# A change to a kernel

A Trainium2 kernel in raw Bass. Each change is traced through the code before it is run; then its result is given, and at the end why.

## The inputs

From the reference program:

~~~python
D_MODEL = 1024
BATCH = 1
SEQ = 256
DEPTH = 2
D_FF = 2816
NORM_EPS = 1e-6
HY_WIDTH = D_MODEL // 4
HY_ORDER = 2
HY_SHORT = 3
HY_BANDS = 16
HY_EMB = 1 + 2 * HY_BANDS
HY_FILTER_HIDDEN = 64
HY_FAST_DECAY_PCT = 0.3
HY_SLOW_DECAY_PCT = 1.5
HY_DECAY_TARGET = 1e-2
HY_DECAY_SHIFT = 0.0
HY_IN = (HY_ORDER + 1) * HY_WIDTH
MLA_HEADS = 4
MLA_QK_NOPE = 128
MLA_QK_ROPE = 64
MLA_V_HEAD = 128
MLA_Q_LORA = D_MODEL // 4
MLA_KV_LORA = D_MODEL // 8
MLA_WIDTH = MLA_HEADS * MLA_V_HEAD
ROPE_BASE = 10000.0
Q_BLOCK = 128
GLA_HEADS = 4
GLA_WIDTH = D_MODEL // 4
GLA_KEY = GLA_WIDTH // 2
GLA_DK = GLA_KEY // GLA_HEADS
GLA_DV = GLA_WIDTH // GLA_HEADS
GLA_GATE_RANK = 16
GLA_GATE_NORM = 16.0
GLA_CHUNK = 64
MIX_WIDTH = HY_WIDTH + MLA_WIDTH + GLA_WIDTH
IN_SPLITS = (HY_IN, MLA_Q_LORA, MLA_KV_LORA, MLA_QK_ROPE, GLA_KEY, GLA_KEY, GLA_WIDTH, GLA_GATE_RANK, GLA_GATE_RANK, GLA_WIDTH)
IN_WIDTH = sum(IN_SPLITS)
kernel_name = 'hybrid_hyena_mla_gla_macaron_encoder'
~~~

The reference program's inputs, by name, type and shape:

~~~text
x: float32 [1, 256, 1024]
ffn1_norm: float32 [2, 1024]
ffn1_w_gate: float32 [2, 1024, 2816]
ffn1_w_up: float32 [2, 1024, 2816]
ffn1_w_down: float32 [2, 2816, 1024]
mix_norm: float32 [2, 1024]
w_in: float32 [2, 1024, 2016]
hy_conv_w: float32 [2, 3, 768]
hy_conv_b: float32 [2, 768]
hy_filt_w1: float32 [2, 33, 64]
hy_filt_b1: float32 [2, 64]
hy_filt_freq1: float32 [2, 64]
hy_filt_w2: float32 [2, 64, 64]
hy_filt_b2: float32 [2, 64]
hy_filt_freq2: float32 [2, 64]
hy_filt_w3: float32 [2, 64, 1024]
hy_skip: float32 [2, 2, 256]
hy_out_norm: float32 [2, 256]
mla_q_norm: float32 [2, 256]
mla_w_uq: float32 [2, 256, 768]
mla_kv_norm: float32 [2, 128]
mla_w_ukv: float32 [2, 128, 1024]
mla_out_norm: float32 [2, 512]
gla_w_gate_fwd: float32 [2, 16, 128]
gla_b_gate_fwd: float32 [2, 128]
gla_w_gate_bwd: float32 [2, 16, 128]
gla_b_gate_bwd: float32 [2, 128]
gla_head_norm: float32 [2, 64]
w_out: float32 [2, 1024, 1024]
ffn2_norm: float32 [2, 1024]
ffn2_w_gate: float32 [2, 1024, 2816]
ffn2_w_up: float32 [2, 1024, 2816]
ffn2_w_down: float32 [2, 2816, 1024]
final_norm: float32 [1024]
~~~

## The kernel

This version passes the check below. Parts that the changes do not touch are left out, as marked.

~~~python
from contextlib import ExitStack
import math
import numpy as np
import concourse.bass as bass
from concourse import mybir
F32 = mybir.dt.float32
F32R = mybir.dt.float32r
U8 = mybir.dt.uint8
ACT = mybir.ActivationFunctionType
ALU = mybir.AluOpType
AX = mybir.AxisListType
P = 128
SEQ, D, FF, DEPTH = 256, 1024, 2816, 2
T = SEQ // P
KD = D // P
CH = FF // 256
RING = 3
SLOT = 4 * 512
FFN_SLOTS = 3 * CH
MIX = FFN_SLOTS
MIX_SLOTS = 15
FFN2 = MIX + MIX_SLOTS
SLOTS = FFN2 + FFN_SLOTS
S_G3, S_G2, S_G1, S_G4, S_UQN, S_UQR, S_UKV, S_WO = (MIX + n for n in (0, 2, 4, 6, 8, 9, 10, 11))
assert SLOTS % RING == 0 and CH % 2 == 1
HYW, HYE, HYF = 256, 33, 64
H, DN, DR, DV = 4, 128, 64, 128
GDK, GDV = 32, 64
LEVELS = 8
EPS = 1e-6
MLA_SCALE = float(DN + DR) ** -0.5
(C_G1, C_GM, C_G2, C_QN, C_KVN, C_GO, C_W0, C_W1, C_W2, C_CB, C_BG, C_FB1, C_FF1, C_FB2, C_FF2,
 NPAR) = np.cumsum([0, 8, 8, 8, 2, 1, 8, 6, 6, 6, 6, 2, 1, 1, 1, 1]).tolist()
I_D, I_CQ, I_M, I_H, I_G, I_EPS, I_POW, NCST = (128 + np.cumsum([0, 2, 4, 2, 2, 8, 8, 8])).tolist()
F_WIN, F_Z, F_W1, F_W2, F_W3, F_DFT, F_SKIP, NFIL = np.cumsum([0, 1024, 256, 64, 64, 1024, 768, 512]).tolist()
T_SS, T_R, T_S4, T_R4, T_SM, T_RM, T_SH, T_RH, T_S8, T_R8, T_MX, T_RS, T_RR, NST = np.cumsum(
    [0, 4, 2, 4, 4, 2, 2, 2, 2, 8, 8, 8, 8, 8]).tolist()
TWO_PI_A, TWO_PI_B = 6.28125, 2029.0 / 2 ** 20
# ... lines 39 to 49 stand in the diff
    def at(self, l, v=1):
        return l * self.per + v
def pos(n):
    return (n + 1) % RING
def build(nc, x_d, w_d, par_d, cst_d, fil_d, gate_d, dft_d, rope_d, mask_d, fin_d, out_d):
    with ExitStack() as ctx:
        def sb(name, shape, dt=F32):
            return ctx.enter_context(nc.sbuf_tensor(name, shape, dt))
        def mark(name, per):
            return Mark(ctx.enter_context(nc.semaphore(name)), per)
        raw = [sb(f"w_raw{i}", [P, 4, 512]) for i in range(RING)]
        WH = [sb(f"w_high{i}", [P, 4, 512], F32R) for i in range(RING)]
        WL = [sb(f"w_low{i}", [P, 4, 512], F32R) for i in range(RING)]
        x = sb("x", [P, T, D])
        xn = sb("x_normed", [P, T, D])
        XH = sb("xT_high", [P, KD, SEQ], F32R)
        XL = sb("xT_low", [P, KD, SEQ], F32R)
        sg = sb("silu_gate", [P, 2, SEQ])
        hid = sb("hidden", [P, 2, SEQ])
# ... lines 69 to 71 left out
        diag = sb("diag_rstd", [P, T, P])
# ... lines 73 to 75 left out
        par = sb("par", [P, NPAR])
        cst = sb("constants", [P, NCST])
        ident = cst[:, 0:P]
        st = sb("statistics", [P, NST])
# ... lines 80 to 83 left out
        wg = sb("gate_weights", [P, 2, P])
# ... lines 85 to 104 left out
        AD = view(H, T, P)
        AC = view(H, T, P)
        Y = view(4, SEQ)
        TT = view(4, SEQ)
        filter_cols = cols[0]
        KR = view(SEQ)
        QK = view(2, SEQ)
        G = view(4, SEQ)
        Z = scratch[:, cols[0]:cols[0] + 4 * SEQ].rearrange("p (a b c) -> p a b c", a=2, b=2)
        QKL = [view(2, SEQ), view(2, SEQ)]
        VG, RG = view(T, 256), view(T, 256)
        C = view(4, SEQ)
# ... lines 117 to 120 left out
        at = NFIL
# ... lines 122 to 127 left out
        PS = ctx.enter_context(nc.psum_tensor("psum", [P, 8, 512], F32))
        s_in0, s_in1, s_cst, s_in = (mark(n, 0) for n in ("x_first_half", "x_second_half", "params_landed", "constants_landed"))
        landed = [mark(f"slot_landed{i}", SLOTS // RING * 16) for i in range(RING)]
        s_hi, s_lo, s_used = mark("slot_high", SLOTS), mark("slot_low", SLOTS), mark("slot_used", SLOTS)
# ... lines 132 to 139 stand in the diff
        f_mm, f_arg, f_sin = mark("filter_mm", 2), mark("sine_argument", 2), mark("sine", 2)
# ... lines 141 to 143 left out
        g_qk, g_in, g_z, g_az = mark("gla_qk", 1), mark("gate_in", 1), mark("gate_mm", 1), mark("gate_logits", 1)
        g_ln, g_g0 = mark("gate_log", 1), mark("gate_exponents", 1)
        g_e, g_lq, g_gu = mark("level_exp", LEVELS), mark("level_qk", LEVELS), mark("level_exponents", LEVELS - 1)
        g_ls, g_la = mark("level_scores", LEVELS + 1), mark("level_scores_kept", LEVELS + 1)
        g_vr = mark("gla_vr", 2)
        g_o, g_sq, g_s8, g_r8, g_y, g_r = (mark(n, 1) for n in ("gla_out", "gla_squares", "gla_sums", "gla_rstd", "gla_y", "gla_silu"))
# ... lines 150 to 154 left out
        a_o, a_oe = mark("attended", 2), mark("attended_scaled", 2)
        a_sq, a_r, a_y = mark("mla_squares", 2), mark("mla_rstd", 1), mark("mla_y", 1)
        h_u, h_pr, h_y, h_inv, h_z = (mark(n, 2) for n in ("hy_dft", "hy_products", "hy_spectrum", "hy_inverse", "hy_gated"))
        h_sq, h_r, h_yy = mark("hy_squares", 2), mark("hy_rstd", 1), mark("hy_y", 1)
        s_step = {n: mark(f"step_{n}", 0) for n in ("pe", "pool", "dve")}
        chain = {n: mark(f"order_{n}", LINKS[n]) for n in LINKS}
# ... lines 161 to 163 left out
            def link(l, ins):
                linked[name] += 1
                ins.then_inc(chain[name].sem, 1)
                e.wait_ge(chain[name].sem, chain[name].at(l, linked[name]))
            return link
        def hold(e, name):
            e.sem_inc(s_step[name].sem, 1)
        def used(l, n):
            return s_used.at(l, n + RING + 1)
        block = ctx.enter_context(nc.Block())
        @block.sync
        def _(e):
            def fetch(n, p):
                src = w_d[bass.ds(n, 1), :, :].rearrange("s p n -> (s p) n")
                e.dma_start(raw[p][:].rearrange("p a b -> p (a b)"), src).then_inc(landed[p].sem, 16)
            def stream(first, last):
                with e.Fori(first, last) as i:
# ... lines 181 to 197 stand in the diff
            e.wait_ge(s_out.sem, T * 16)
        @block.gpsimd
        def _(e):
# ... lines 201 to 203 left out
            def rstd(l, m, v, src, dst, inv, n, done):
                e.wait_ge(m.sem, m.at(l, v))
                a, b = st[:, src:src + n], st[:, dst:dst + n]
                link(l, e.tensor_tensor(b, a, cst[:, inv:inv + n], ALU.mult))
# ... lines 208 to 219 stand in the diff
                g = [G[:, n, :].rearrange("p (a w b) -> p a w b", w=2, b=B) for n in range(4)]
# ... lines 221 to 229 left out
            with e.Fori(0, DEPTH) as l:
# ... lines 231 to 251 left out
                e.tensor_tensor(xn[:, :, 768:1024], TT[:, 0:2, :], TT[:, 2:4, :], ALU.add).then_inc(a_qr.sem, 1)
                levels(l, 0)
                e.wait_ge(h_pr.sem, h_pr.at(l, 2))
# ... lines 255 to 289 stand in the diff
                e.wait_ge(s_used.sem, l * SLOTS + n + 1)
                e.activation(WH[p][:], raw[p][:], ACT.Copy).then_inc(s_hi.sem, 1)
# ... lines 292 to 298 stand in the diff
            def turned_high(l, j, g, bank, tiles, col):
                e.wait_ge(s_tr.sem, s_tr.at(l, 4 * j + g + 1))
                for n, k in enumerate(tiles):
# ... lines 302 to 309 stand in the diff
                    turned_high(l, turn, g, g, (2 * g, 2 * g + 1), col)
            def silu(l, q, f, pr, slot):
                e.wait_ge(s_used.sem, used(l, slot))
# ... lines 313 to 346 left out
            def copy(dst, src, m=None, **kw):
                r = e.activation(dst, src, ACT.Copy, **kw)
                if m is not None:
                    r.then_inc(m.sem, 1)
# ... lines 351 to 369 left out
            def probs(l, s):
                e.wait_ge(a_mx.sem, a_mx.at(l, s + 1))
                if s:
                    e.wait_ge(a_pt.sem, a_pt.at(l, s))
                for h in range(H):
                    c = T_MX + 4 * s + h
                    r = e.activation(PE_[:, h, :], PS[:, 4 + h // 2, (h % 2) * SEQ:(h % 2 + 1) * SEQ], ACT.Exp,
                                     scale=MLA_SCALE, bias=st[:, c:c + 1], accum_out=st[:, T_RS + 4 * s + h:T_RS + 4 * s + h + 1])
                r.then_inc(a_p.sem, 1)
            def probs_turned(l, s):
                e.wait_ge(a_pt.sem, a_pt.at(l, s + 1))
# ... lines 381 to 392 stand in the diff
                r.then_inc(q_ss.sem, 1)
                hi(l, S_G1); hi(l, S_G1 + 1)
                e.wait_ge(s_used.sem, used(l, S_G2 + 1))
# ... lines 396 to 399 left out
                for n in range(2):
# ... lines 401 to 406 stand in the diff
                    e.wait_ge(k_mm.sem, k_mm.at(l, n + 1))
# ... lines 408 to 438 left out
                e.wait_ge(a_qtr.sem, a_qtr.at(l))
# ... lines 440 to 479 stand in the diff
            def lo(l, n, p=None):
                p = pos(n) if p is None else p
                e.wait_ge(s_hi.sem, s_hi.at(l, n + 1))
                e.tensor_tensor(WL[p][:], raw[p][:], WH[p][:].bitcast(F32), ALU.subtract).then_inc(s_lo.sem, 1)
            def turned_low(l, j, g, bank, tiles, col):
                e.wait_ge(s_xh.sem, s_xh.at(l, 4 * j + g + 1))
                for n, k in enumerate(tiles):
# ... lines 487 to 498 stand in the diff
                e.wait_ge(s_silu.sem, s_silu.at(l, 2 * q + f + 1))
                e.tensor_tensor(hid[:, f, :], sg[:, f, :], PS[:, 4 + 2 * pr + f, SEQ:2 * SEQ], ALU.mult).then_inc(s_h.sem, 1)
# ... lines 501 to 513 stand in the diff
                e.wait_ge(f_mm.sem, f_mm.at(l, n + 1))
# ... lines 515 to 518 left out
                for c in (TWO_PI_A, TWO_PI_B, TWO_PI_C):
# ... lines 520 to 527 stand in the diff
                    q = f * CH + (c - 1)
# ... lines 529 to 547 left out
                ht_low(l, q, 1, pr)
# ... lines 549 to 555 stand in the diff
                                               in1=C[:, dst, 1:SEQ], op0=ALU.mult, op1=ALU.add))
                e.scalar_tensor_tensor(out=C[:, dst, 0:SEQ - 1], in0=PS[:, bank, 1:SEQ], scalar=par[:, C_W2 + tile:C_W2 + tile + 1],
                                       in1=C[:, dst, 0:SEQ - 1], op0=ALU.mult, op1=ALU.add).then_inc(c_conv.sem, 1)
            def level_qk(l, b):
                e.wait_ge(g_e.sem, g_e.at(l, b + 1))
# ... lines 561 to 574 stand in the diff
                link(l, e.tensor_reduce(st[:, c:c + 4], PS[:, 4:6, :].rearrange("p b (h k) -> p (b h) k", h=2), AX.X, ALU.max))
                e.tensor_scalar(st[:, c:c + 4], st[:, c:c + 4], -MLA_SCALE, None, ALU.mult).then_inc(a_mx.sem, 1)
            def attended(l, s):
                e.wait_ge(a_o.sem, a_o.at(l, s + 1))
                a, b = T_RS + 4 * s, T_RR + 4 * s
                link(l, e.reciprocal(st[:, b:b + 4], st[:, a:a + 4]))
                r = st[:, b:b + 4]
                r = bass.AP(r.tensor, r.offset, [r.ap[0], [1, H], [0, DV]])
                e.tensor_tensor(xn[:, s, 256:768].rearrange("p (h d) -> p h d", h=H), PS[:, 4, :].rearrange("p (h d) -> p h d", h=H),
                                r, ALU.mult).then_inc(a_oe.sem, 1)
# ... lines 585 to 596 left out
            def gated(l, o, b):
                e.wait_ge(h_inv.sem, h_inv.at(l, o + 1))
                dst = NV[:, 0] if o == 0 else xn[:, :, 0:256]
                e.tensor_tensor(dst, PS[:, b, :].rearrange("p (t n) -> p t n", t=T), NV[:, 1 + o], ALU.mult).then_inc(h_z.sem, 1)
# ... lines 601 to 604 left out
            e.wait_ge(s_cst.sem, 48)
            with e.Fori(0, DEPTH) as l:
                ffn(l, 0, 0, 0, 0, C_G1)
# ... lines 608 to 623 stand in the diff
                        c = T_R4 + 2 * t + n
                        r = e.tensor_scalar(xn[:, t, 256 + a:256 + b], PS[:, 5 + t, a:b], st[:, c:c + 1], None, ALU.mult)
# ... lines 626 to 628 left out
                e.tensor_tensor(KT[:, 1, :, 0:32], kr[:, :, 32:64], rope[:, 1, :, 0:32], ALU.mult)
# ... lines 630 to 639 stand in the diff
                                               in1=HH[:, n, :].bitcast(F32), op0=ALU.mult, op1=ALU.subtract)
                r.then_inc(q_lo.sem, 1)
                e.wait_ge(q_hi.sem, q_hi.at(l, 2))
# ... lines 643 to 648 stand in the diff
                link(l, e.tensor_scalar(Z[:, 0], Z[:, 0], 0.0, 1 / 16, ALU.min, ALU.mult))
                e.scalar_tensor_tensor(out=G[:, 1, :], in0=Z[:, 1, 0, :], scalar=-1 / 16, in1=Z[:, 0, 0, :], op0=ALU.mult, op1=ALU.add)
                e.scalar_tensor_tensor(out=G[:, 0, :], in0=Z[:, 1, 1, :], scalar=-1 / 16, in1=Z[:, 0, 1, :], op0=ALU.mult, op1=ALU.add).then_inc(g_g0.sem, 1)
# ... lines 652 to 668 left out
                e.tensor_tensor(t2[:, :, :, 32:64], q[:, :, :, 0:32], rp(1, 32, 64), ALU.mult).then_inc(a_qt.sem, 1)
                gated(l, 0, 0)
                level_qk(l, 0)
# ... lines 672 to 709 stand in the diff
# ... lines 710 to 713 left out
                link(l, e.tensor_tensor(og, PS[:, 7, :].rearrange("p (n d) -> p n d", d=GDV), r8, ALU.mult))
# ... lines 715 to 732 stand in the diff
            e.sem_inc(s_used.sem, RING)
            def passes(out, ah, al, bh, bl, start, stop):
                e.matmul(out, ah, bh, start=start, stop=False)
                e.matmul(out, ah, bl, start=False, stop=False)
                return e.matmul(out, al, bh, start=False, stop=stop)
            def turn_group(l, j, g, bank, tiles):
                for n, k in enumerate(tiles):
                    for t in range(T):
# ... lines 741 to 755 stand in the diff
            def rows(l, turn, n, half, width, banks, inc=None):
# ... lines 757 to 767 left out
            def columns(l, turn, n, half, tiles):
                p = pos(n)
                e.wait_ge(s_lo.sem, s_lo.at(l, n + 1))
                for kk in range(4):
                    k = half * 4 + kk
                    x_tile(l, turn, k, True)
                    for c, b in tiles:
                        r = passes(PS[:, b, 0:SEQ], WH[p][:, kk, c:c + P], WL[p][:, kk, c:c + P], XH[:, k, :], XL[:, k, :], k == 0, k == KD - 1)
                return r
            def down(l, n, p, q, pr, first, last, f):
                e.wait_ge(s_lo.sem, s_lo.at(l, n + 1))
                for h in range(2):
                    e.wait_ge(s_hl.sem, s_hl.at(l, 2 * q + h + 1))
                    for t in range(T):
# ... lines 782 to 789 stand in the diff
# ... lines 790 to 804 left out
            def ffn(l, f, base, j, turn):
# ... lines 806 to 808 left out
# ... lines 809 to 814 stand in the diff
# ... lines 815 to 817 left out
# ... lines 818 to 832 stand in the diff
                qk = QK if b < 0 else QKL[b % 2]
# ... lines 834 to 840 stand in the diff
# ... lines 841 to 846 left out
            def hy_inverse(l, o, b):
                e.wait_ge(h_y.sem, h_y.at(l, o + 1))
                for t in range(T):
                    for m in range(4):
                        r = e.matmul(PS[:, b, t * 256:(t + 1) * 256], idft[:, m, t * P:(t + 1) * P], Y[:, m, :], start=(m == 0), stop=(m == 3))
                r.then_inc(h_inv.sem, 1)
            def scores(l, s):
                for h in range(H):
                    out = PS[:, 4 + h // 2, (h % 2) * SEQ:(h % 2 + 1) * SEQ]
                    e.matmul(out, QN[:, h, s * P:(s + 1) * P], KN[:, h, :], start=True, stop=False)
                    r = e.matmul(out, QR[0:DR, h, s * P:(s + 1) * P], KR[0:DR, :], start=False, stop=True)
                r.then_inc(a_s.sem, 1)
# ... lines 859 to 870 left out
            def turn_conv(l, dst, bank):
                for t in range(T):
# ... lines 873 to 878 stand in the diff
# ... lines 879 to 883 left out
# ... lines 884 to 898 stand in the diff
                    for t in range(T):
                        r = e.transpose(PS[:, 5, n * SEQ + t * P:n * SEQ + (t + 1) * P], xn[:, t, 256 + n * P:256 + (n + 1) * P], ident)
# ... lines 901 to 908 stand in the diff
# ... lines 909 to 911 left out
                    for p in range(T):
                        if what is None:
                            w, h = dft[:, p, (b - 2) * P:(b - 1) * P], HS
                        else:
# ... lines 916 to 921 stand in the diff
                for i in range(2):
                    columns(l, 1, S_G1 + i, i, [(128 * n, n) for n in range(4)]).then_inc(s_used.sem, 1)
# ... lines 924 to 969 left out
# ... lines 970 to 992 stand in the diff
                        for t in range(T):
                            a = AD[:, h, s, :] if t == s else AC[:, h, t, :]
                            r = e.matmul(PS[:, 7, s * 256 + h * GDV:s * 256 + (h + 1) * GDV], a, VG[:, t, h * GDV:(h + 1) * GDV],
# ... lines 996 to 1018 stand in the diff
N_IN = 3
def ffn_slots(gate, up, down):
    out, last = [], None
    for c in range(CH):
        at = slice(c * 256, (c + 1) * 256)
# ... lines 1024 to 1029 left out
        last = down[at].reshape(2, P, D).transpose(1, 0, 2).reshape(P, SLOT)
# ... lines 1031 to 1034 left out
        at = 0
# ... lines 1036 to 1088 left out
    cst = np.zeros((P, NCST), f32)
# ... lines 1090 to 1106 left out
    slots, par = [], np.zeros((P, DEPTH + 1, NPAR), f32)
# ... lines 1108 to 1147 left out
~~~

## The check

Each version is built for the chip and then run in the instruction-level simulator with its race detector on. The run must end, and the outputs must be finite and agree with the reference within bounds. A version can fail by a data race, a semaphore race, a deadlock, NaN or inf, wrong values, a read of memory that it has not written, or a refusal by the build. The simulator fills memory that was never written with NaN and refuses most reads of bytes that still belong to an earlier tile.

## Change 1, to the kernel above

~~~diff
--- before.py
+++ after.py
@@ -39,11 +39,11 @@
 TWO_PI_C = 2 * math.pi - TWO_PI_A - TWO_PI_B
 ROUND = 1.5 * 2 ** 23
 PI_F = 3.1415925
-Y_TILES = [(2, 3), (4, 5), (0, 1), (6, 7)]
-Y_BANKS = [4, 5, 6, 4]
+Y_TILES = [(0, 1), (2, 3), (4, 5), (6, 7)]
+Y_BANKS = [6, 4, 5, 4]
 NORMS = 3
 TURNS = 4
-LINKS = {"dve": 24, "pool": 43, "act": 2}
+LINKS = {"dve": 24, "pool": 49, "act": 2}
 class Mark:
     def __init__(self, sem, per):
         self.sem, self.per = sem, per
@@ -132,8 +132,8 @@
         s_par, s_mask = mark("params_copied", 1), mark("masks_made", 0)
         s_fil1, s_fil = mark("filter_mlp_landed", 16), mark("filter_pack_landed", 64)
         s_x = mark("x_updated", 4 * NORMS)
-        s_ss, s_rstd, s_dg = mark("squares_summed", 4 * NORMS), mark("rstd", NORMS), mark("rstd_diagonal", 2 * NORMS)
-        s_d0 = mark("first_tokens_summed", 2)
+        s_ss, s_rstd, s_dg = mark("squares_summed", 4 * NORMS), mark("rstd", 2 * NORMS), mark("rstd_diagonal", 2 * NORMS)
+        s_sum = mark("bank_summed", 3 * NORMS)
         s_tr, s_xh, s_xl = (mark(n, 4 * TURNS) for n in ("turned", "turned_high", "turned_low"))
         s_silu, s_h, s_hh, s_hl = (mark(n, 4 * CH) for n in ("silu", "hidden_done", "hT_high_done", "hT_low_done"))
         s_y, s_out = mark("final_normed", 0), mark("out_landed", 0)
@@ -181,17 +181,20 @@
                     for u in range(RING):
                         e.wait_ge(s_lo.sem, (i - 1) * RING + u + 1)
                         fetch(i * RING + u, pos(u))
-            fetch(0, pos(0))
-            e.wait_ge(s_in0.sem, 16)
-            e.wait_ge(s_in1.sem, 16)
-            fetch(1, pos(1))
-            fetch(2, pos(2))
+            for t, m in ((0, s_in0), (1, s_in1)):
+                e.dma_start(x[:, t, :], x_d[t * P:(t + 1) * P, :]).then_inc(m.sem, 16)
+            for n in range(RING):
+                fetch(n, pos(n))
             stream(1, FFN_SLOTS // RING // 2)
             for dst, src in ((dft[:].rearrange("p a b -> p (a b)"), dft_d[:, 0:1024]),
                              (idft[:].rearrange("p a b -> p (a b)"), dft_d[:, 1024:2048]),
                              (rope[:].rearrange("p a b c -> p (a b c)"), rope_d)):
                 e.dma_start(dst, src).then_inc(s_in.sem, 16)
             stream(FFN_SLOTS // RING // 2, DEPTH * SLOTS // RING)
+            e.wait_ge(s_lo.sem, DEPTH * SLOTS - RING + 1)
+            e.dma_start(raw[pos(0)][:].rearrange("p a b -> p (a b)"), w_d[0]).then_inc(landed[pos(0)].sem, 16)
+            e.wait_ge(s_x.sem, s_x.at(DEPTH - 1, 12))
+            e.dma_start(C.rearrange("p a b -> p (a b)"), fin_d.rearrange("(a d) -> a d", a=1).to_broadcast([P, D])).then_inc(s_in.sem, 16)
             for t in range(T):
                 e.wait_ge(s_y.sem, t + 1)
                 e.dma_start(out_d[t * P:(t + 1) * P, :], xn[:, t, :]).then_inc(s_out.sem, 16)
@@ -208,12 +211,13 @@
                 link(l, e.tensor_tensor(b, b, cst[:, I_EPS:I_EPS + n], ALU.add))
                 e.tensor_tensor(b, b, cst[:, I_POW:I_POW + n], ALU.pow).then_inc(done.sem, 1)
             def x_rstd(l, j):
-                r = st[:, T_R:T_R + 2]
-                e.wait_ge(s_ss.sem, s_ss.at(l, 4 * j + 3))
-                link(l, e.tensor_tensor(r, st[:, T_SS:T_SS + 2], cst[:, I_D:I_D + 2], ALU.add))
-                e.wait_ge(s_ss.sem, s_ss.at(l, 4 * j + 4))
-                link(l, e.tensor_tensor(r, r, st[:, T_SS + 2:T_SS + 4], ALU.add))
-                e.tensor_tensor(r, r, cst[:, I_POW:I_POW + 2], ALU.pow).then_inc(s_rstd.sem, 1)
+                for t in range(T):
+                    r = st[:, T_R + t:T_R + t + 1]
+                    e.wait_ge(s_ss.sem, s_ss.at(l, 4 * j + 2 * t + 1))
+                    link(l, e.tensor_tensor(r, st[:, T_SS + 2 * t:T_SS + 2 * t + 1], cst[:, I_D:I_D + 1], ALU.add))
+                    e.wait_ge(s_ss.sem, s_ss.at(l, 4 * j + 2 * t + 2))
+                    link(l, e.tensor_tensor(r, r, st[:, T_SS + 2 * t + 1:T_SS + 2 * t + 2], ALU.add))
+                    e.tensor_tensor(r, r, cst[:, I_POW:I_POW + 1], ALU.pow).then_inc(s_rstd.sem, 1)
             def levels(l, b):
                 B = 1 << b
                 e.wait_ge(g_e.sem, g_e.at(l, b + 1))
@@ -255,35 +259,31 @@
                 e.tensor_tensor(Y, Y, TT, ALU.add).then_inc(h_y.sem, 1)
                 levels(l, 1)
                 levels(l, 2)
-                levels(l, 3)
-                levels(l, 4)
-                levels(l, 5)
-                levels(l, 6)
                 rstd(l, h_sq, 2, T_SH, T_RH, I_H, 2, h_r)
+                for b in range(3, LEVELS - 1):
+                    levels(l, b)
                 rstd(l, a_sq, 2, T_SM, T_RM, I_M, 2, a_r)
                 rstd(l, g_s8, 1, T_S8, T_R8, I_G, 8, g_r8)
                 x_rstd(l, 2)
                 e.wait_ge(s_x.sem, s_x.at(l, 4 * NORMS + 4))
                 hold(e, "pool")
                 e.tensor_copy(par[:], par_next[:, bass.ds(l, 1), :].rearrange("p a b -> p (a b)")).then_inc(s_par.sem, 1)
-            r = st[:, T_R:T_R + 2]
             last = DEPTH * LINKS["pool"]
-            e.wait_ge(s_ss.sem, s_ss.at(DEPTH, 4))
-            e.tensor_tensor(r, st[:, T_SS:T_SS + 2], cst[:, I_D:I_D + 2], ALU.add).then_inc(chain["pool"].sem, 1)
-            e.wait_ge(chain["pool"].sem, last + 1)
-            e.tensor_tensor(r, r, st[:, T_SS + 2:T_SS + 4], ALU.add).then_inc(chain["pool"].sem, 1)
-            e.wait_ge(chain["pool"].sem, last + 2)
-            e.tensor_tensor(r, r, cst[:, I_POW:I_POW + 2], ALU.pow).then_inc(s_rstd.sem, 1)
+            for t in range(T):
+                r = st[:, T_R + t:T_R + t + 1]
+                e.wait_ge(s_ss.sem, s_ss.at(DEPTH, 2 * t + 1))
+                e.tensor_tensor(r, st[:, T_SS + 2 * t:T_SS + 2 * t + 1], cst[:, I_D:I_D + 1], ALU.add).then_inc(chain["pool"].sem, 1)
+                e.wait_ge(chain["pool"].sem, last + 2 * t + 1)
+                e.wait_ge(s_ss.sem, s_ss.at(DEPTH, 2 * t + 2))
+                e.tensor_tensor(r, r, st[:, T_SS + 2 * t + 1:T_SS + 2 * t + 2], ALU.add).then_inc(chain["pool"].sem, 1)
+                e.wait_ge(chain["pool"].sem, last + 2 * t + 2)
+                e.tensor_tensor(r, r, cst[:, I_POW:I_POW + 1], ALU.pow).then_inc(s_rstd.sem, 1)
         @block.scalar
         def _(e):
             link = linker(e, "act")
-            for t, m in ((0, s_in0), (1, s_in1)):
-                e.dma_start(x[:, t, :], x_d[t * P:(t + 1) * P, :]).then_inc(m.sem, 16)
             e.dma_start(cst[:], cst_d).then_inc(s_cst.sem, 16)
             e.dma_start(par[:], par_d[:, 0:NPAR]).then_inc(s_cst.sem, 16)
             e.dma_start(par_next[:].rearrange("p a b -> p (a b)"), par_d[:, NPAR:]).then_inc(s_cst.sem, 16)
-            e.wait_ge(s_cst.sem, 48)
-            e.sem_inc(s_par.sem, 1)
             def hi(l, n, occ=None):
                 p, k = (pos(n), n // RING + 1) if occ is None else occ
                 e.wait_ge(landed[p].sem, l * landed[p].per + k * 16)
@@ -292,7 +292,7 @@
             def squares(l, j):
                 for t in range(T):
                     for n in range(2):
-                        q, c = 2 * t + n, T_SS + 2 * n + t
+                        q, c = 2 * t + n, T_SS + 2 * t + n
                         e.wait_ge(s_x.sem, s_x.at(l, 4 * j + 1 + q))
                         e.activation(xn[:, t, n * 512:(n + 1) * 512], x[:, t, n * 512:(n + 1) * 512], ACT.Square,
                                      accum_out=st[:, c:c + 1]).then_inc(s_ss.sem, 1)
@@ -302,8 +302,9 @@
                     r = e.activation(XH[:, k, :], PS[:, bank, n * SEQ:(n + 1) * SEQ], ACT.Copy, scale=par[:, col + k:col + k + 1])
                 r.then_inc(s_xh.sem, 1)
             def norm(l, j, turn, col, slot):
-                hi(l, slot)
-                squares(l, j)
+                if j:
+                    hi(l, slot)
+                    squares(l, j)
                 hi(l, slot + 1)
                 e.wait_ge(s_par.sem, s_par.at(l))
                 for g in range(4):
@@ -381,12 +382,15 @@
                 if s:
                     e.wait_ge(a_o.sem, a_o.at(l, s))
                 copy(PT.rearrange("p a h c -> p (a h c)"), PS[:, 4:6, :], a_pte)
+            squares(0, 0)
+            hi(0, 0)
+            e.wait_ge(s_cst.sem, 48)
+            e.sem_inc(s_par.sem, 1)
             with e.Fori(0, DEPTH) as l:
                 ffn(l, 0, 0, 0, 0, C_G1)
                 norm(l, 1, 1, C_GM, S_G3)
                 hi(l, S_G2); hi(l, S_G2 + 1)
                 e.wait_ge(s_used.sem, used(l, S_G3 + 1))
-                copy(hid[64:96, 0, :], PS[64:96, 4, 0:SEQ], g_in)
                 for t in range(T):
                     e.activation(RG[:, t, :], PS[:, 5 + t, 0:256], ACT.Square, accum_out=st[:, T_S4 + 2 * t:T_S4 + 2 * t + 1])
                     r = e.activation(VG[:, t, 0:128], PS[:, 5 + t, 256:384], ACT.Square, accum_out=st[:, T_S4 + 2 * t + 1:T_S4 + 2 * t + 2])
@@ -401,6 +405,7 @@
                     r = e.activation(HH[:, n, :], PS[:, 5, n * SEQ:(n + 1) * SEQ], ACT.Copy, scale=par[:, C_QN + n:C_QN + n + 1])
                 r.then_inc(q_hi.sem, 1)
                 e.wait_ge(q_tr.sem, q_tr.at(l, 2))
+                copy(hid[64:96, 0, :], PS[64:96, 6, SEQ:2 * SEQ], g_in)
                 copy(KR[0:DR, :], PS[0:DR, 6, SEQ:2 * SEQ], q_krt)
                 copy(KVH[:], PS[:, 6, 0:SEQ], q_hi, scale=par[:, C_KVN:C_KVN + 1])
                 for n, (dst, b) in enumerate(((KB[:], 4), (KA[:, 0, :], 2), (KA[:, 1, :], 3), (KI[:, 0, :], 0), (KI[:, 1, :], 1))):
@@ -440,40 +445,40 @@
                 for n in range(2):
                     copy(QR[0:DR, 2 * n:2 * n + 2, :].rearrange("p a b -> p (a b)"), PS[0:DR, 2 + n, :], a_qre)
                 hi(l, S_WO + 1)
+                probs(l, 0)
                 e.wait_ge(g_ls.sem, g_ls.at(l, 1))
                 copy(AD.rearrange("p h t c -> p h (t c)"), PS[:, 0:4, 0:256], g_la)
                 level_exp(l, 1)
-                probs(l, 0)
                 hi(l, S_WO + 2)
+                probs_turned(l, 0)
                 level_exp(l, 2)
-                probs_turned(l, 0)
+                e.wait_ge(h_z.sem, h_z.at(l, 2))
+                for t in range(T):
+                    e.activation(TT[:, t, :], xn[:, t, 0:256], ACT.Square, accum_out=st[:, T_SH + t:T_SH + t + 1]).then_inc(h_sq.sem, 1)
                 level_exp(l, 3)
+                probs(l, 1)
                 level_exp(l, 4)
-                probs(l, 1)
+                turned_high(l, 2, 0, Y_BANKS[0], Y_TILES[0], C_GO)
                 level_exp(l, 5)
                 probs_turned(l, 1)
                 level_exp(l, 6)
-                e.wait_ge(h_z.sem, h_z.at(l, 2))
-                for t in range(T):
-                    e.activation(TT[:, t, :], xn[:, t, 0:256], ACT.Square, accum_out=st[:, T_SH + t:T_SH + t + 1]).then_inc(h_sq.sem, 1)
-                level_exp(l, 7)
                 for s in range(T):
                     e.wait_ge(a_oe.sem, a_oe.at(l, s + 1))
                     e.activation(C[:, 2 * s:2 * s + 2, :].rearrange("p a b -> p (a b)"), xn[:, s, 256:768], ACT.Square,
                                  accum_out=st[:, T_SM + s:T_SM + s + 1]).then_inc(a_sq.sem, 1)
+                level_exp(l, 7)
                 e.wait_ge(g_ls.sem, g_ls.at(l, LEVELS + 1))
-                copy(AC.rearrange("p h t c -> p h (t c)"), PS[:, 0:4, 0:256], g_la)
-                e.activation(RG, RG, ACT.Silu).then_inc(g_r.sem, 1)
-                for g in range(2):
+                copy(AC.rearrange("p h t c -> p h (t c)"), PS[:, 4:8, 0:256], g_la)
+                for g in range(1, 3):
                     turned_high(l, 2, g, Y_BANKS[g], Y_TILES[g], C_GO)
                 e.wait_ge(g_o.sem, g_o.at(l))
                 e.activation(sg[:].rearrange("p a b -> p (a b)"), PS[:, 7, :], ACT.Square).then_inc(g_sq.sem, 1)
+                e.activation(RG, RG, ACT.Silu).then_inc(g_r.sem, 1)
                 hi(l, S_WO + 3)
-                for g in range(2, 4):
-                    turned_high(l, 2, g, Y_BANKS[g], Y_TILES[g], C_GO)
+                turned_high(l, 2, 3, Y_BANKS[3], Y_TILES[3], C_GO)
                 ffn(l, 1, FFN2, 2, 3, C_G2)
-            e.dma_start(C.rearrange("p a b -> p (a b)"), fin_d.rearrange("(a d) -> a d", a=1).to_broadcast([P, D])).then_inc(s_in.sem, 16)
-            squares(DEPTH, 0)
+                hi(l, SLOTS)
+                squares(l, NORMS)
         @block.vector
         def _(e):
             link = linker(e, "dve")
@@ -487,12 +492,10 @@
                     r = e.scalar_tensor_tensor(out=XL[:, k, :], in0=PS[:, bank, n * SEQ:(n + 1) * SEQ], scalar=par[:, col + k:col + k + 1],
                                                in1=XH[:, k, :].bitcast(F32), op0=ALU.mult, op1=ALU.subtract)
                 r.then_inc(s_xl.sem, 1)
-            def diagonal(l, j):
-                e.wait_ge(s_rstd.sem, s_rstd.at(l, j + 1))
-                for t in range(T):
-                    e.tensor_scalar(diag[:, t, :], ident, st[:, T_R + t:T_R + t + 1], float(D) ** 0.5, ALU.mult, ALU.mult).then_inc(s_dg.sem, 1)
-            def norm(l, j, turn, col):
-                diagonal(l, j)
+            def diagonal(l, j, t):
+                e.wait_ge(s_rstd.sem, s_rstd.at(l, 2 * j + t + 1))
+                e.tensor_scalar(diag[:, t, :], ident, st[:, T_R + t:T_R + t + 1], float(D) ** 0.5, ALU.mult, ALU.mult).then_inc(s_dg.sem, 1)
+            def norm_low(l, turn, col):
                 for g in range(4):
                     turned_low(l, turn, g, g, (2 * g, 2 * g + 1), col)
             def gate(l, q, f, pr):
@@ -501,13 +504,13 @@
             def ht_low(l, q, f, pr):
                 e.wait_ge(s_hh.sem, s_hh.at(l, 2 * q + f + 1))
                 e.tensor_tensor(HLB[pr][:, f, :], hid[:, f, :], HHB[pr][:, f, :].bitcast(F32), ALU.subtract).then_inc(s_hl.sem, 1)
-            def update(l, slot, scale, f=None):
-                for t in range(T):
-                    if t == 0 and f is not None:
-                        e.wait_ge(s_d0.sem, s_d0.at(l, f + 1))
-                    else:
-                        e.wait_ge(s_used.sem, used(l, slot))
+            def update(l, slot, scale, j):
+                for t in range(T):
                     for n in range(2):
+                        if t * n:
+                            e.wait_ge(s_used.sem, used(l, slot))
+                        else:
+                            e.wait_ge(s_sum.sem, s_sum.at(l, 3 * j + 2 * t + n + 1))
                         xs = x[:, t, n * 512:(n + 1) * 512]
                         e.scalar_tensor_tensor(out=xs, in0=PS[:, t * 2 + n, :], scalar=scale, in1=xs, op0=ALU.mult, op1=ALU.add).then_inc(s_x.sem, 1)
             def argument(l, n, bank, b, f):
@@ -520,8 +523,10 @@
                     link(l, e.scalar_tensor_tensor(out=a, in0=t, scalar=-c, in1=a, op0=ALU.mult, op1=ALU.add))
                 e.tensor_scalar(a, a, PI_F, -PI_F, ALU.min, ALU.max).then_inc(f_arg.sem, 1)
             def ffn(l, f, base, j, turn, col):
+                diagonal(l, j, 0)
                 lo(l, base)
-                norm(l, j, turn, col)
+                diagonal(l, j, 1)
+                norm_low(l, turn, col)
                 lo(l, base + 1)
                 lo(l, base + 2); lo(l, base + 3)
                 def chunk(c, pr):
@@ -549,7 +554,7 @@
                 if f == 0:
                     argument(l, 1, 7, C_FB2, C_FF2)
                     lo(l, S_G3)
-                update(l, base + FFN_SLOTS - 1, 0.5, f)
+                update(l, base + FFN_SLOTS - 1, 0.5, 2 * f)
             def taps(l, n, tile, bank, dst):
                 e.wait_ge(c_base.sem, c_base.at(l, n))
                 link(l, e.scalar_tensor_tensor(out=C[:, dst, 1:SEQ], in0=PS[:, bank, 0:SEQ - 1], scalar=par[:, C_W0 + tile:C_W0 + tile + 1],
@@ -561,14 +566,14 @@
                 if b >= 2:
                     e.wait_ge(g_ls.sem, g_ls.at(l, b))
                 e.tensor_tensor(QKL[b % 2], QK, sg[:], ALU.mult).then_inc(g_lq.sem, 1)
-            def level_keep(l, b):
+            def level_keep(l, b, bank=0):
                 e.wait_ge(g_ls.sem, g_ls.at(l, b + 2))
                 if b == 0:
                     e.wait_ge(g_la.sem, g_la.at(l, 1))
                 hold(e, "dve")
                 m = mask[:, b, :]
                 m = bass.AP(m.tensor, m.offset, [m.ap[0], [0, H], [0, T], [1, P]])
-                e.copy_predicated(AD, m, PS[:, 0:4, 0:256].rearrange("p h (t c) -> p h t c", t=T)).then_inc(g_la.sem, 1)
+                e.copy_predicated(AD, m, PS[:, bank:bank + 4, 0:256].rearrange("p h (t c) -> p h t c", t=T)).then_inc(g_la.sem, 1)
             def score_max(l, s):
                 e.wait_ge(a_s.sem, a_s.at(l, s + 1))
                 c = T_MX + 4 * s
@@ -608,16 +613,17 @@
                 e.wait_ge(s_in.sem, 16 * N_IN)
                 e.wait_ge(s_mask.sem, 16)
                 e.wait_ge(s_fil.sem, s_fil.at(l, 64))
+                diagonal(l, 1, 0)
                 for o in range(2):
                     for p in range(T):
                         e.wait_ge(f_w3.sem, f_w3.at(l, o * 2 + p + 1))
                         e.tensor_tensor(HW[:, o, p, :], PS[:, 4 + o * 2 + p, :], fil[:, F_WIN + p * 512:F_WIN + (p + 1) * 512], ALU.mult).then_inc(f_hw.sem, 1)
-                diagonal(l, 1)
-                for g in range(4):
-                    turned_low(l, 1, g, g, (2 * g, 2 * g + 1), C_GM)
+                diagonal(l, 1, 1)
+                norm_low(l, 1, C_GM)
                 lo(l, S_G3 + 1)
                 lo(l, S_G2); lo(l, S_G2 + 1)
                 e.wait_ge(s_used.sem, used(l, S_G3 + 1))
+                e.tensor_copy(xn[:, :, 704:736], PS[:, 5:7, 448:480])
                 e.wait_ge(q_r.sem, q_r.at(l))
                 for t in range(T):
                     for n, (a, b) in enumerate(((0, 256), (256, 384))):
@@ -630,10 +636,6 @@
                 e.tensor_tensor(KT[:, 1, :, 32:64], kr[:, :, 0:32], rope[:, 1, :, 32:64], ALU.mult).then_inc(q_kt.sem, 1)
                 lo(l, S_G1)
                 taps(l, 1, 4, 0, 0); taps(l, 2, 5, 1, 1)
-                e.wait_ge(g_z.sem, g_z.at(l))
-                for d in range(2):
-                    r = e.tensor_scalar(Z[:, 0, d, :], PS[:, 7, d * SEQ:(d + 1) * SEQ], par[:, C_BG + d:C_BG + d + 1], None, ALU.add)
-                r.then_inc(g_az.sem, 1)
                 e.wait_ge(q_hi.sem, q_hi.at(l, 1))
                 for n in range(2):
                     r = e.scalar_tensor_tensor(out=HL[:, n, :], in0=PS[:, 5, n * SEQ:(n + 1) * SEQ], scalar=par[:, C_QN + n:C_QN + n + 1],
@@ -643,6 +645,10 @@
                 e.scalar_tensor_tensor(out=KVL[:], in0=PS[:, 6, 0:SEQ], scalar=par[:, C_KVN:C_KVN + 1],
                                        in1=KVH[:].bitcast(F32), op0=ALU.mult, op1=ALU.subtract).then_inc(q_lo.sem, 1)
                 lo(l, S_G1 + 1)
+                e.wait_ge(g_z.sem, g_z.at(l))
+                for d in range(2):
+                    r = e.tensor_scalar(Z[:, 0, d, :], PS[:, 7, d * SEQ:(d + 1) * SEQ], par[:, C_BG + d:C_BG + d + 1], None, ALU.add)
+                r.then_inc(g_az.sem, 1)
                 lo(l, S_G4)
                 e.memset(G[:, 2:4, :], 0.0)
                 e.wait_ge(g_ln.sem, g_ln.at(l))
@@ -672,38 +678,39 @@
                 lo(l, S_WO)
                 e.wait_ge(a_qr.sem, a_qr.at(l))
                 products(l, 1, 6)
+                score_max(l, 0)
                 level_qk(l, 1)
                 lo(l, S_WO + 1)
-                score_max(l, 0)
+                gated(l, 1, 6)
                 level_keep(l, 0)
                 level_qk(l, 2)
                 level_keep(l, 1)
+                attended(l, 0)
                 level_qk(l, 3)
-                lo(l, S_WO + 2)
-                attended(l, 0)
                 level_keep(l, 2)
-                level_qk(l, 4)
                 score_max(l, 1)
-                level_keep(l, 3)
-                level_qk(l, 5)
-                gated(l, 1, 6)
-                level_keep(l, 4)
-                level_qk(l, 6)
-                level_keep(l, 5)
-                level_qk(l, 7)
-                attended(l, 1)
-                level_keep(l, 6)
                 e.wait_ge(h_r.sem, h_r.at(l))
                 for t in range(T):
                     v = xn[:, t, 0:256]
                     r = e.tensor_scalar(v, v, st[:, T_RH + t:T_RH + t + 1], None, ALU.mult)
                 r.then_inc(h_yy.sem, 1)
+                level_qk(l, 4)
+                level_keep(l, 3)
+                turned_low(l, 2, 0, Y_BANKS[0], Y_TILES[0], C_GO)
+                level_qk(l, 5)
+                level_keep(l, 4)
+                lo(l, S_WO + 2)
+                attended(l, 1)
+                level_qk(l, 6)
+                level_keep(l, 5, 4)
+                level_qk(l, 7)
+                level_keep(l, 6, 4)
                 e.wait_ge(a_r.sem, a_r.at(l))
                 for t in range(T):
                     v = xn[:, t, 256:768]
                     r = e.tensor_scalar(v, v, st[:, T_RM + t:T_RM + t + 1], None, ALU.mult)
                 r.then_inc(a_y.sem, 1)
-                for g in range(2):
+                for g in range(1, 3):
                     turned_low(l, 2, g, Y_BANKS[g], Y_TILES[g], C_GO)
                 e.wait_ge(g_sq.sem, g_sq.at(l))
                 e.tensor_reduce(st[:, T_S8:T_S8 + 8], sg[:].rearrange("p t (h d) -> p (t h) d", d=GDV), AX.X, ALU.add).then_inc(g_s8.sem, 1)
@@ -715,18 +722,17 @@
                 e.wait_ge(g_r.sem, g_r.at(l))
                 e.tensor_tensor(xn[:, :, 768:1024], hid[:], RG, ALU.mult).then_inc(g_y.sem, 1)
                 lo(l, S_WO + 3)
-                for g in range(2, 4):
-                    turned_low(l, 2, g, Y_BANKS[g], Y_TILES[g], C_GO)
-                update(l, S_WO + 3, 1.0)
+                turned_low(l, 2, 3, Y_BANKS[3], Y_TILES[3], C_GO)
+                update(l, S_WO + 3, 1.0, 1)
                 ffn(l, 1, FFN2, 2, 3, C_G2)
             e.wait_ge(s_in.sem, 16 * (N_IN + 1))
-            e.wait_ge(s_rstd.sem, s_rstd.at(DEPTH))
             last = DEPTH * LINKS["dve"]
-            r = st[:, T_R:T_R + 2]
-            e.tensor_scalar(r, r, float(D) ** 0.5, None, ALU.mult).then_inc(chain["dve"].sem, 1)
-            e.wait_ge(chain["dve"].sem, last + 1)
             for t in range(T):
-                e.scalar_tensor_tensor(out=xn[:, t, :], in0=x[:, t, :], scalar=st[:, T_R + t:T_R + t + 1], in1=C.rearrange("p a b -> p (a b)"),
+                r = st[:, T_R + t:T_R + t + 1]
+                e.wait_ge(s_rstd.sem, s_rstd.at(DEPTH, t + 1))
+                e.tensor_scalar(r, r, float(D) ** 0.5, None, ALU.mult).then_inc(chain["dve"].sem, 1)
+                e.wait_ge(chain["dve"].sem, last + t + 1)
+                e.scalar_tensor_tensor(out=xn[:, t, :], in0=x[:, t, :], scalar=r, in1=C.rearrange("p a b -> p (a b)"),
                                        op0=ALU.mult, op1=ALU.mult).then_inc(s_y.sem, 1)
         @block.tensor
         def _(e):
@@ -741,15 +747,13 @@
                         r = e.transpose(PS[:, bank, n * SEQ + t * P:n * SEQ + (t + 1) * P], xn[:, t, k * P:(k + 1) * P], ident)
                 r.then_inc(s_tr.sem, 1)
             def norm(l, j, turn):
-                for g in range(4):
-                    for n in range(2):
-                        k = 2 * g + n
-                        for t in range(T):
-                            if g == 0 and n == 0:
-                                e.wait_ge(s_dg.sem, s_dg.at(l, 2 * j + t + 1))
-                            r = e.matmul(PS[:, g, n * SEQ + t * P:n * SEQ + (t + 1) * P], x[:, t, k * P:(k + 1) * P], diag[:, t, :],
-                                         start=True, stop=True)
-                    r.then_inc(s_tr.sem, 1)
+                for t in range(T):
+                    e.wait_ge(s_dg.sem, s_dg.at(l, 2 * j + t + 1))
+                    for k in range(KD):
+                        r = e.matmul(PS[:, k // 2, (k % 2) * SEQ + t * P:(k % 2) * SEQ + (t + 1) * P], x[:, t, k * P:(k + 1) * P], diag[:, t, :],
+                                     start=True, stop=True)
+                        if t == 1 and k % 2:
+                            r.then_inc(s_tr.sem, 1)
             def x_tile(l, turn, k, first):
                 if first and k % 2 == 0:
                     e.wait_ge(s_xl.sem, s_xl.at(l, 4 * turn + k // 2 + 1))
@@ -782,8 +786,8 @@
                         for m in range(2):
                             r = passes(PS[:, t * 2 + m, :], HHB[pr][:, h, t * P:(t + 1) * P], HLB[pr][:, h, t * P:(t + 1) * P],
                                        WH[p][:, h * 2 + m, :], WL[p][:, h * 2 + m, :], first and h == 0, last and h == 1)
-                        if last and h == 1 and t == 0:
-                            r.then_inc(s_d0.sem, 1)
+                            if last and h == 1 and t * m == 0:
+                                r.then_inc(s_sum.sem, 1)
                 r.then_inc(s_used.sem, 1)
             def gate_up(l, turn, n, p, half, pr, first):
                 e.wait_ge(s_lo.sem, s_lo.at(l, n + 1))
@@ -809,6 +813,8 @@
                 def chunk(c, pr, first=False):
                     q = f * CH + (c - 1)
                     gate_up(l, turn, base + 3 * c - 1, pos(base + 2), 0, pr, False)
+                    if f == 0 and not first and pr == 0:
+                        e.wait_ge(f_arg.sem, f_arg.at(l, 1))
                     gate_up(l, turn, base + 3 * c, pos(base), 1, pr, False)
                     if f == 0 and first:
                         e.wait_ge(s_hl.sem, s_hl.at(l, 2))
@@ -818,15 +824,12 @@
                     down(l, base + 3 * c + 1, pos(base + 1), q, 1 - pr, first, False, f)
                 last = CH - 1
                 chunk(1, 1, True)
-                if f == 0:
-                    e.wait_ge(f_arg.sem, f_arg.at(l, 1))
-                    hold(e, "pe")
                 with e.Fori(0, (CH - 3) // 2) as i:
                     chunk(i * 2 + 2, 0)
                     chunk(i * 2 + 3, 1)
                 chunk(last, last % 2)
                 down(l, base + FFN_SLOTS - 1, pos(base + FFN_SLOTS - 1), f * CH + last, last % 2, False, True, f)
-            def level_scores(l, b):
+            def level_scores(l, b, bank=0):
                 if b >= 0:
                     e.wait_ge(g_lq.sem, g_lq.at(l, b + 1))
                     e.wait_ge(g_la.sem, g_la.at(l, b + 1))
@@ -834,7 +837,7 @@
                 for t in range(T):
                     o = t if b < LEVELS - 1 else 1 - t
                     for h in range(H):
-                        r = e.matmul(PS[:, h, t * P:(t + 1) * P], qk[32 * h:32 * h + 32, 1, t * P:(t + 1) * P],
+                        r = e.matmul(PS[:, bank + h, t * P:(t + 1) * P], qk[32 * h:32 * h + 32, 1, t * P:(t + 1) * P],
                                      qk[32 * h:32 * h + 32, 0, o * P:(o + 1) * P], start=True, stop=True)
                 r.then_inc(g_ls.sem, 1)
             def hy_dft(l, o, b):
@@ -873,6 +876,14 @@
                     for j in range(2):
                         r = e.transpose(PS[:, bank, t * 256 + j * P:t * 256 + (j + 1) * P], C[:, dst + j, t * P:(t + 1) * P], ident)
                 r.then_inc(c_tr.sem, 1)
+            def project(l, g, t, i):
+                p, k = pos(S_WO + g), Y_TILES[g][i]
+                for m in range(2):
+                    r = passes(PS[:, t * 2 + m, :], XH[:, k, t * P:(t + 1) * P], XL[:, k, t * P:(t + 1) * P],
+                               WH[p][:, 2 * i + m, :], WL[p][:, 2 * i + m, :], g == 0 and i == 0, g == 3 and i == 1)
+                    if g == 3 and i == 1 and t * m == 0:
+                        r.then_inc(s_sum.sem, 1)
+                return r
             with e.Fori(0, DEPTH) as l:
                 ffn(l, 0, 0, 0, 0)
                 e.wait_ge(s_in.sem, 16 * N_IN)
@@ -884,15 +895,9 @@
                 norm(l, 1, 1)
                 e.wait_ge(f_hw.sem, f_hw.at(l, 4))
                 for i in range(2):
-                    rows(l, 1, S_G3 + i, i, 448, (5, 6))
-                    columns(l, 1, S_G3 + i, i, [(384, 4)]).then_inc(s_used.sem, 1)
+                    rows(l, 1, S_G3 + i, i, 480, (5, 6)).then_inc(s_used.sem, 1)
                 for i in range(2):
                     columns(l, 1, S_G2 + i, i, [(128 * n, n) for n in range(4)]).then_inc(s_used.sem, 1)
-                e.wait_ge(s_fil.sem, s_fil.at(l, 64))
-                e.wait_ge(g_in.sem, g_in.at(l))
-                for d in range(2):
-                    r = e.matmul(PS[:, 7, d * SEQ:(d + 1) * SEQ], wg[64:96, d, :], hid[64:96, 0, :], start=True, stop=True)
-                r.then_inc(g_z.sem, 1)
                 e.wait_ge(q_n.sem, q_n.at(l))
                 e.wait_ge(q_kr.sem, q_kr.at(l))
                 for n in range(2):
@@ -901,8 +906,9 @@
                 r.then_inc(q_tr.sem, 1)
                 for t in range(T):
                     e.transpose(PS[:, 6, t * P:(t + 1) * P], xn[:, t, 512:640], ident)
-                    r = e.transpose(PS[0:DR, 6, SEQ + t * P:SEQ + (t + 1) * P], xn[:, t, 640:704], ident)
+                    r = e.transpose(PS[:, 6, SEQ + t * P:SEQ + (t + 1) * P], xn[:, t, 640:768], ident)
                 r.then_inc(q_tr.sem, 1)
+                e.wait_ge(s_fil.sem, s_fil.at(l, 64))
                 e.wait_ge(f_hs.sem, f_hs.at(l))
                 for b, what in ((4, 256), (2, None), (3, None), (0, 0), (1, P)):
                     if b == 2:
@@ -916,6 +922,11 @@
                             w, h = fil[:, F_DFT + p * 384 + what:F_DFT + p * 384 + what + P], HS if b == 4 else HD
                         r = e.matmul(PS[:, b, :], w, h[:, p, :], start=(p == 0), stop=(p == T - 1))
                     r.then_inc(k_mm.sem, 1)
+                    if b == 4:
+                        e.wait_ge(g_in.sem, g_in.at(l))
+                        for d in range(2):
+                            r = e.matmul(PS[:, 7, d * SEQ:(d + 1) * SEQ], wg[64:96, d, :], hid[64:96, 0, :], start=True, stop=True)
+                        r.then_inc(g_z.sem, 1)
                 e.wait_ge(g_az.sem, g_az.at(l))
                 turn_conv(l, 0, 7)
                 e.wait_ge(k_ev.sem, k_ev.at(l, 5))
@@ -970,23 +981,33 @@
                 e.wait_ge(h_z.sem, h_z.at(l, 1))
                 hy_dft(l, 1, 6)
                 e.wait_ge(a_qre.sem, a_qre.at(l, 2))
+                scores(l, 0)
                 level_scores(l, -1)
-                scores(l, 0)
+                hy_inverse(l, 1, 6)
                 level_scores(l, 0)
                 turn_probs(l, 0)
-                hy_inverse(l, 1, 6)
                 level_scores(l, 1)
                 attend(l, 0)
                 level_scores(l, 2)
                 e.wait_ge(a_oe.sem, a_oe.at(l, 1))
                 scores(l, 1)
                 level_scores(l, 3)
+                e.wait_ge(h_yy.sem, h_yy.at(l))
+                turn_group(l, 2, 0, Y_BANKS[0], Y_TILES[0])
                 level_scores(l, 4)
                 turn_probs(l, 1)
-                level_scores(l, 5)
                 attend(l, 1)
-                level_scores(l, 6)
-                level_scores(l, 7)
+                e.wait_ge(g_la.sem, g_la.at(l, 6))
+                e.wait_ge(s_lo.sem, s_lo.at(l, S_WO + 1))
+                e.wait_ge(s_xl.sem, s_xl.at(l, 9))
+                project(l, 0, 0, 0)
+                e.wait_ge(a_oe.sem, a_oe.at(l, 2))
+                level_scores(l, 5, 4)
+                project(l, 0, 0, 1)
+                level_scores(l, 6, 4)
+                project(l, 0, 1, 0)
+                level_scores(l, 7, 4)
+                project(l, 0, 1, 1).then_inc(s_used.sem, 1)
                 e.wait_ge(g_la.sem, g_la.at(l, LEVELS + 1))
                 for s in range(T):
                     for h in range(H):
@@ -996,23 +1017,17 @@
                                          start=(t == 0), stop=(t == T - 1))
                 r.then_inc(g_o.sem, 1)
                 e.wait_ge(a_y.sem, a_y.at(l))
-                for g in range(2):
+                for g in range(1, 3):
                     turn_group(l, 2, g, Y_BANKS[g], Y_TILES[g])
-                e.wait_ge(h_yy.sem, h_yy.at(l))
-                turn_group(l, 2, 2, Y_BANKS[2], Y_TILES[2])
-                for g in range(4):
+                for g in range(1, 4):
                     if g == 2:
                         e.wait_ge(g_y.sem, g_y.at(l))
                         turn_group(l, 2, 3, Y_BANKS[3], Y_TILES[3])
-                    n = S_WO + g
-                    p = pos(n)
-                    e.wait_ge(s_lo.sem, s_lo.at(l, n + 1))
+                    e.wait_ge(s_lo.sem, s_lo.at(l, S_WO + g + 1))
                     e.wait_ge(s_xl.sem, s_xl.at(l, 8 + g + 1))
                     for t in range(T):
-                        for i, k in enumerate(Y_TILES[g]):
-                            for m in range(2):
-                                r = passes(PS[:, t * 2 + m, :], XH[:, k, t * P:(t + 1) * P], XL[:, k, t * P:(t + 1) * P],
-                                           WH[p][:, 2 * i + m, :], WL[p][:, 2 * i + m, :], g == 0 and i == 0, g == 3 and i == 1)
+                        for i in range(2):
+                            r = project(l, g, t, i)
                     r.then_inc(s_used.sem, 1)
                 ffn(l, 1, FFN2, 2, 3)
         assert linked == LINKS, linked
~~~

### Trace

1. Hunks in order.
 - Constants: `Y_TILES`, `Y_BANKS` become 6, 4, 5, 4; pool `LINKS` 43 to 49.
 - Marks: `s_rstd` 2 per norm; `s_d0` becomes `s_sum`, 9 per layer.
 - Sync: loads `x`, one extra fetch of slot 0, and `fin_d` into `C`.
 - Pool: `x_rstd` split by `t`; hyena `rstd` after level 2.
 - ACT: squares pipelined across layers; `g_in` read from bank 6; level order changed; `hi(l, SLOTS)`.
 - DVE: diagonals split; `update` waits per bank; a new `tensor_copy` from banks 5 and 6; levels 5 and 6 kept from banks 4 to 7.
 - PE: `norm` with `t` outermost; `f_arg` wait moved; rows of width 480; wider transpose; `project` interleaved with levels 5 to 7.

2. Pool links. `x_rstd` held two links and now holds four, three calls per layer: 43 + 6 = 49. The tail adds `last + 1` to `last + 4`, each waited in order. Counts close.

3. Last fetch. SLOTS = 33 + 15 + 33 = 81, and `pos(81)` = 1 = `pos(0)`. For l=0, `hi(0, 81)` waits landed 28·16, group 27 of the stream. For l=1 it waits 27·16 + 28·16 = 55·16; the stream gives 54 fetches on that ring and the extra one the 55th. The extra fetch waits `s_lo` 160, so slot 159 (position 1) has been consumed. The `s_used` wait is 81 + 82 = 163 = 3 + 160, so PE is done with slot 159. `if j:` skips the hi that was already made. Closed.

4. `s_sum`. `down` increments at (t,m) = (0,0), (0,1), (1,0) when last and h=1: three. `project` does so at g=3, i=1: three. `update` waits 3j+1, 3j+2, 3j+3, then `used`. j is 0, 1, 2 in time order, 9 per layer. Each wait covers its own finished bank. Closed.

5. PE `norm`: the t=0 pass writes banks 0 to 3 after only diag 0. Could `update` of t=1 still be reading banks 2 and 3? `diagonal` is a DVE instruction issued after all four updates; the Trainium skill's VectorE page gives a strict FIFO whose next op starts after the pipe drains. Each matmul is a group of its own, so the repeated `start=True` loses no data. `s_tr` gets four increments, at k = 1, 3, 5, 7 of t=1. Closed.

6. Level cycle. ACT `probs(0)` needs `score_max(0)`, now before `level_qk(1)`, and `scores(0)` is first on PE. `hy_inverse(1)` needs `h_y` 2, from pool after `products`. `gated(1)` then feeds `h_sq`, pool `rstd` after `levels(2)`, then `h_yy`. PE `turn_group(0)` comes after `level_scores(3)`; DVE reaches `h_yy` before `level_qk(4)`. ACT `turned_high(2,0)` follows `level_exp(4)`. `attended(1)` needs `probs_turned(1)`, after `level_exp(5)`, whose pool step `levels(4)` needs only `g_e` 5. No cycle in the printed lines.

7. Banks in that stretch. `project` writes banks 0 and 1 after `g_la` 6, which is `level_keep(4)`. `level_scores(5, 4)` writes banks 4 to 7: bank 6 is released by `s_xl` 9, bank 4 by `a_oe` 2. `level_keep(5, 4)` waits `g_ls` 7, the seventh scores. ACT copies banks 4 to 7 at `g_ls` 9, and PE then waits `g_la` 9 before writing bank 7. Group 3 reuses bank 4 after `s_xl` 10. `start` is set only at g=0, i=0 per bank, nothing else writes banks 0 to 3 between, so partial sums survive.

8. Gate input. Columns 448:480 of the row product go to `xn` 704:736; the transpose of 640:768 puts them on partitions 64 to 95 of bank 6, where `g_in` reads. Columns 736:768 hold finite squares. The copy precedes the later DVE increment of `q_n`. DVE waits `g_z` after `q_lo`, and PE makes it after the bank 4 product, which needs only `f_hs` and `g_in`. Values close. `rows(...).then_inc` needs `rows` to return its instruction; that line is left out.

9. Who else touches banks 5 and 6 at the new copy? DVE: `e.wait_ge(s_used.sem, used(l, S_G3 + 1))`, then `e.tensor_copy(xn[:, :, 704:736], PS[:, 5:7, 448:480])`, then only afterwards `e.wait_ge(q_r.sem, q_r.at(l))`. ACT: the same `used(l, S_G3 + 1)`, then `e.activation(RG[:, t, :], PS[:, 5 + t, 0:256], ACT.Square, ...)` and the 256:384 read. Both engines are released by one increment. Formerly every DVE read of these banks stood behind `q_r`, which pool makes after ACT's `q_ss`, so the two were serialized.

10. Does anything else order the pair? Before its wait DVE does `lo(l, S_G2 + 1)`, which needs ACT's `hi(l, S_G2 + 1)`, and that precedes ACT's squares, so it gives no order after them. No semaphore runs from the squares to the copy or back. All 128 partitions are used by both. Disjoint columns do not help: the Trainium skill's PSUM page says two engines in one bank and quadrant collide even when both read, with wrong read data and an error.

11. `f_arg`. The wait now sits after half 0 of a chunk with pr=0, which writes the pr=0 banks. The bank of `argument(l, 0, ...)` and its place against `lo` of slot base+5 are left out, so this stays undecided.

12. `fin_d` into `C` waits `s_x.at(1, 12)` = 24, after the last mixer update, so `a_sq`'s writes to `C` are complete. The views that could share `C` with FFN buffers are left out. `diagonal(l, 1, 0)` before the HW products needs pool's `x_rstd(l, 1)`, also left out.

13. Ranking. The counts, ring and level cycle close. The unordered ACT and DVE reads of banks 5 and 6 follow from printed lines and occur in layer 0, ahead of anything later. It remains open whether the detector counts two reads as a bank conflict. The forecast is a PSUM bank conflict, with moderate confidence.

Verdict before the run: it fails with a data race (chance of passing: 45 in 100).

### Result

The version failed with a data race.

~~~text
PsumBankConflict: PSUM bank conflict (core 0): Activation READ(psum) and the earlier DVE READ(psum) both use PSUM bank 5, partitions 0-31, and nothing orders them: the earlier instruction is DVE instruction #124 and engine Activation is only synchronized with DVE instructions through #121.
Prior Instruction I-1755 : DVE TensorCopy wait:S[slot_used]>=R[DVE_tmp_1752] out=[dt.float32@x_normed_set+704:[[2048, 128], [1024, 2], [1, 32]]] in=[dt.float32@psum_set+3008:[[4096, 128], [512, 2], [1, 32]]] 
Current Instruction I-862 : ACT Activation wait:S[slot_used]>=R[Activation_tmp_859] out=[dt.float32@mixer_scratch_set+13568:[[16896, 128], [1, 256]], dt.float32@statistics_set+6:[[62, 128], [1, 1]]] in=[dt.float32@psum_set+2560:[[4096, 128], [1, 256]], 0, 1, 0] func=ActivationFunctionType.Square 
~~~

## Trying a fix

Steps 9 and 10 found this fault: DVE instruction #124 is the new `tensor_copy`, and Activation's `Square` meets it in bank 5 while synchronized only through #121. Issuing the copy after the existing `q_r` wait places it behind both engines' shared release, with no new semaphore.

~~~diff
--- before.py
+++ after.py
@@ -624,6 +624,6 @@
                 lo(l, S_G2); lo(l, S_G2 + 1)
                 e.wait_ge(s_used.sem, used(l, S_G3 + 1))
+                e.wait_ge(q_r.sem, q_r.at(l))
                 e.tensor_copy(xn[:, :, 704:736], PS[:, 5:7, 448:480])
-                e.wait_ge(q_r.sem, q_r.at(l))
                 for t in range(T):
                     for n, (a, b) in enumerate(((0, 256), (256, 384))):
~~~

Pool makes `q_r` after ACT's `q_ss`, so the squares end before the copy reads banks 5 and 6. The copy still precedes DVE's `q_n`, so the transposes see its columns. Counts and space stay the same, and no cycle appears, since `q_ss` does not depend on the copy. A second fault may have been hidden: the `f_arg` placement and the views sharing `C` rest on left-out lines. Passing is somewhat more likely than not. Chance of passing: 70 in 100.

The patched version passed the check.

The pass confirms that the new order clears the conflict and that no second fault shows in the simulator; the patched version was not run on a chip. It cures the fault and leaves the rest of the change as it was. "behind both engines' shared release" misnames the order: `s_used` already held the copy. The `q_ss` to `q_r` chain and `q_n` rested on left-out lines.

## Why change 1 failed

The deciding rule is in the Trainium skill's PSUM page: two engines may not be in one bank and quadrant at once, reads against reads included. Before the change the `tensor_copy` did not exist, and the DVE's normalizing reads of banks 5 and 6 stood after `q_r`. A chip would be harmed whenever the reads overlap: wrong read data and `PSUM_COLLISION` (not run).

The trace in hindsight. The forecast was right, by the real cause. Steps 9 and 10 decided it.

Step 5 is false in "whose next op starts after the pipe drains": the page it names says that a next op that is not held starts earlier. The strict FIFO is stated on the PSUM page.

Step 6's "needs only `g_e` 5" rests on partly omitted `levels` lines. Step 8 is inexact in "which needs only `f_hs` and `g_in`": PE also waits for `q_n`, `q_kr` and `s_fil` before the bank 4 product, and it waits for `g_in` only after that product, ahead of the gate matmuls.

Step 9 is too wide in "every DVE read of these banks": the `HW` products read banks 4 to 7 earlier, ahead of `q_r`; the statement holds for the reads of the S_G3 result. Step 8's `q_n` increment, step 9's link from `q_ss` to `q_r` and step 12's view layout also rest on left-out lines.

The message settles step 13's doubt: the detector counts two reads. The patched version keeps the `f_arg` placement, the `fin_d` load and the return of `rows`, so the doubts of steps 8, 11 and 12 cause no failure in the simulator.

To carry over. When a change adds or moves an access to a PSUM bank on one engine, check that a semaphore orders it against every other engine's access to that bank and quadrant, reads and disjoint columns included; two engines released by the same increment are not ordered against each other by it.
